# A change to a kernel

A Trainium2 kernel in raw Bass. Each change is traced through the code before it is run; then its result is given, and at the end why.

## The inputs

From the reference program:

~~~python
D_MODEL = 1024
BATCH = 1
SEQ = 512
DEPTH = 2
GRID_W = 64
N_MEM = 256
HEAD_DIM = 64
N_BRANCH = 4
BRANCH_WIDTH = D_MODEL // N_BRANCH
IN_WIDTH = 9 * BRANCH_WIDTH
RET_HEADS = BRANCH_WIDTH // HEAD_DIM
RET_CHUNK = 128
ROPE_THETA = 10000.0
POOL_WINDOWS = (2, 4, 8, 16)
POOL_GROUPS = len(POOL_WINDOWS)
POOL_GROUP_DIM = BRANCH_WIDTH // POOL_GROUPS
NA_HEADS = BRANCH_WIDTH // HEAD_DIM
NA_WIN_ROWS = 8
NA_WIN_COLS = 16
NA_QBLOCK_COLS = 16
NA_KBLOCK_COLS = 2 * NA_QBLOCK_COLS
MEM_HEADS = BRANCH_WIDTH // HEAD_DIM
FF_HIDDEN = -(-8 * D_MODEL // (3 * 256)) * 256
NEG_INF = -1e30
EPS = 1e-6
MEM_LEN = 256
NORM_EPS = 1e-6
BLOCK = 128
SWA_HEADS = 8
SWA_KV_HEADS = 2
SWA_WINDOW = 128
MLA_HEADS = 8
MLA_Q_RANK = 384
MLA_KV_RANK = 256
MLA_NOPE_DIM = 64
MLA_ROPE_DIM = 32
MLA_V_DIM = 64
A_Q = SWA_HEADS * HEAD_DIM
A_KV = SWA_KV_HEADS * HEAD_DIM
EVEN_IN = A_Q + 2 * A_KV + MLA_Q_RANK + MLA_KV_RANK + MLA_ROPE_DIM
DIL_HEADS = D_MODEL // HEAD_DIM
X_HEADS = 4
def setup_inputs(seed=0):
    out = dict(first_inputs(seed))
    for name, value in second_inputs(seed + 1).items():
        if name != "x":
            out[name + "_2"] = value
    return out
def setup_inputs(seed=0):
    import zlib
    import numpy as np
    out = dict(_drawn_inputs(seed))
    spreads = {}
    factors = {'norm_mem_g': 8.0,
     'ret_norm_g': 6.57,
     'pool_scale': 4.115,
     'na_q_norm_g': 8.0,
     'na_k_norm_g': 8.0,
     'na_rpb': 8.0,
     'mem_q_norm_g': 8.0,
     'mem_k_norm_g': 8.0,
     'norm_ffn_g': 2.91,
     'l0_mix_norm_2': 8.0,
     'l0_sinks_2': 64.0,
     'l0_q_norm_2': 8.0,
     'l0_kv_norm_2': 8.0,
     'l0_x_norm_2': 8.0,
     'l0_mem_norm_2': 8.0,
     'l0_ffn_norm_2': 8.0,
     'l1_mix_norm_2': 8.0,
     'l1_x_norm_2': 8.0,
     'l1_mem_norm_2': 8.0,
     'l1_ffn_norm_2': 25.116,
     'final_norm_2': 7.848}
    for name, (base, spread) in spreads.items():
        noise = np.random.default_rng([zlib.crc32(name.encode()), seed]).standard_normal(out[name].shape)
        drawn = base * np.exp(spread * noise) if base else spread * noise
        out[name] = __import__('jax').numpy.asarray(drawn.astype(out[name].dtype))
    for name, factor in factors.items():
        out[name] = (out[name] * factor).astype(out[name].dtype)
    return out
~~~

## The kernel

This version passes the check below. Parts that the changes do not touch are left out, as marked.

~~~python
from contextlib import ExitStack, contextmanager
import numpy as np
import concourse.bass as bass
from concourse import mybir
F32 = mybir.dt.float32
F32R = mybir.dt.float32r
I32 = mybir.dt.int32
ACT = mybir.ActivationFunctionType
ALU = mybir.AluOpType
AX_X = mybir.AxisListType.X
P = 128
D = 1024
# ... lines 13 to 15 left out
KT = D // P
# ... lines 17 to 29 left out
RW, RA, RD = 4, 4, 2
RR = 2
COLS = {}
def _columns():
    at = 0
# ... lines 35 to 39 left out
    for name, n in (("b0_mix", 8), ("b0_qn", 3), ("b0_kvn", 2), ("b0_x", 8), ("b0_mem", 8), ("b0_ffn", 8),
                    ("b0_sink", 8), ("b1_mix", 8), ("b1_x", 8), ("b1_mem", 8), ("b1_ffn", 8), ("final", 8),
# ... lines 42 to 62 left out
CREDIT = {"pd_done": RD, "sq_used": 2, "acc_part": 2, "qk_full": 2, "e_full": 0, "pv_done": 2}
SAME = {"wsplit": "cdone", "sx_full": "acc_part", "hi_full": "split_full", "sq_full": "sq_used", "mrg_full": "mrg"}
class Counts:
# ... lines 66 to 70 left out
    def take(self, name):
        i = self.n.get(name, 0)
        self.n[name] = i + 1
        return i
    def at(self, name, i):
        return i + 1 + CREDIT.get(name, 0) + self.loop.get(SAME.get(name, name), 0)
    def last(self, name):
        return self.at(name, self.n.get(name, 0) - 1)
    def bank(self, i):
        return i % RA, i // RA + 2 + self.loop.get("banks", 0)
# ... lines 81 to 83 left out
    def repeat(self, eng, times, per):
# ... lines 85 to 87 left out
        with eng.Fori(0, times) as i:
            for name, k in per.items():
                self.loop[name] = old.get(name, 0) + i * k
            self.loop["banks"] = old.get("banks", 0) + i * (per.get("pa_done", 0) // RA)
            assert per.get("pa_done", 0) % RA == 0
            yield i
        for name in set(self.n) | set(per):
            went = self.n.get(name, 0) - first.get(name, 0)
            assert went == per.get(name, 0), (name, went, per.get(name, 0))
            self.n[name] = first.get(name, 0) + went * times
        for name in self.given:
            self.given[name] += (self.given[name] - given.get(name, 0)) * (times - 1)
# ... lines 100 to 102 left out
        self.ins, self.order = ins, order
    def then_inc(self, sem, by):
        self.ins.then_inc(sem, by)
        self.order.last, self.order.item = sem, None
        self.order.count(sem)
    def release(self, pa_done, i):
        self.ins.then_inc(pa_done[i % RA], 1)
        self.order.last, self.order.item = pa_done[i % RA], i
class InOrder:
    def __init__(self, eng, counts, nc):
        self.eng, self.counts, self.last, self.item = eng, counts, None, None
        self.vector, self.scalar = nc.vector, nc.scalar
    def count(self, sem):
        given = self.counts.given
        given[sem.name] = given.get(sem.name, 0) + 1
    def give(self, sem):
        self.eng.sem_inc(sem, 1)
        self.count(sem)
    def wait(self):
        if self.last and self.item is not None:
            self.eng.wait_ge(self.last, self.counts.bank(self.item)[1])
        elif self.last:
            c, name = self.counts, self.last.name
            self.eng.wait_ge(self.last, c.given[name] + CREDIT.get(name, 0) + c.loop.get(SAME.get(name, name), 0))
# ... lines 127 to 129 left out
    def tensor_tensor(self, *args):
        self.wait()
        return Signalled(self.vector.tensor_tensor(*args), self)
# ... lines 133 to 291 left out
def schedule(ph, after=()):
    n = len(ph.tiles)
    total = ph.pairs * n
    for s in range(0, total + 4, 2):
        p, a = divmod(s, n)
        if s < total:
            if a == 0:
                todo = ph.prepare(p + 1) if p + 1 < ph.pairs else list(after)
                share = BESIDE.get(len(todo))
# ... lines 301 to 310 left out
def build(nc, dram):
    ctx = ExitStack()
    with ctx:
        def sb(name, shape, dt=F32):
            return ctx.enter_context(nc.sbuf_tensor(name, shape, dt))
        def sem(name):
            return ctx.enter_context(nc.semaphore(name))
        x = sb("x_res", [P, KT, S])
        h_hi, h_lo = sb("h_hi", [P, KT, S], F32R), sb("h_lo", [P, KT, S], F32R)
# ... lines 320 to 329 left out
        pair2 = sb("pair2", [P, 2, S])
# ... lines 331 to 342 left out
        ident, blockones, ones, swap64, swap96 = (mats[:, k] for k in range(5))
# ... lines 344 to 350 left out
        acc = qs[:, 1]
# ... lines 352 to 360 left out
        mean, correction = pair2[:, 0], pair2[:, 1]
# ... lines 362 to 374 left out
        pa = [ctx.enter_context(nc.psum_tensor(f"pa{i}", [P, S], F32)) for i in range(RA)]
        pd = [ctx.enter_context(nc.psum_tensor(f"pd{i}", [P, S], F32)) for i in range(RD)]
        po = [ctx.enter_context(nc.psum_tensor(f"po{i}", [P, S], F32)) for i in range(2)]
# ... lines 378 to 396 left out
        t_full, hi_full, split_full = sem("t_full"), sem("hi_full"), sem("split_full")
# ... lines 398 to 410 left out
        sx_full = sem("sx_full")
        acc_part = sem("acc_part")
        acc_used = sem("acc_used")
# ... lines 414 to 445 left out
                    for j in range(RR):
                        sp.wait_ge(wsplit, (i - 1) * RR + j + 1)
                        sp.dma_start(raw[:, j], dram["w"][bass.ds(i * RR + j + ahead, 1)].rearrange("a p n -> (a p) n"))\
                          .then_inc(loaded[j], 16)
            n_front = len(FRONT)
            missing = 24 + 5 * KT - n_front
            for l in range(2):
                begin = l * (LAYER - missing)
                for k, row in enumerate(FRONT):
                    load(begin + k, l * LAYER + row)
                    if l == 0 and k == 1:
                        sp.dma_start(rope[:, 0:2], dram["rope1"]).then_inc(rope_in, 16)
                straight(begin + n_front, (l + 1) * (LAYER - missing), (l + 1) * missing)
            begin = 2 * (LAYER - missing)
            for k, row in enumerate(SECOND):
                if isinstance(row, int):
                    load(begin + k, 2 * LAYER + row)
                else:
                    load_halves(begin + k, 2 * LAYER + row[0], row[1])
            straight(begin + len(SECOND), NLOADED, 2 * missing + 3)
        @block.gpsimd
        def _(pool):
            def split(i, j, first):
                pool.wait_ge(loaded[j % RR], (i * (RW // RR) + j // RR + 1) * 16)
                if not first:
                    pool.wait_ge(cdone, (i - 1) * RW + j + 1)
                pool.sem_inc(turn, 1)
                for at in (0, 512):
                    half = slice(at, at + 512)
                    ins = nc.gpsimd.tensor_scalar(w_hi[:, j, half], raw[:, j % RR, half], 1.0, 1.0, ALU.mult, ALU.mult)
                ins.then_inc(rounded, 1)
                pool.wait_ge(rounded, i * RW + j + 1)
                for at in range(0, 1024, 256):
                    part = slice(at, at + 256)
                    ins = nc.gpsimd.tensor_tensor(w_lo[:, j, part], raw[:, j % RR, part], w_hi[:, j, part].bitcast(F32),
                                                  ALU.subtract)
                ins.then_inc(wsplit, 1)
            for j in range(RW):
                split(0, j, True)
            with pool.Fori(1, NLOADED // RW) as i:
                for j in range(RW):
                    split(i, j, False)
            for j in range(NLOADED % RW):
                split(NLOADED // RW, j, False)
        @block.tensor
        def _(pe):
            n = Counts()
            mm = nc.tensor.matmul
            def next_chunk():
                c = n.take("cdone")
                pe.wait_ge(wsplit, n.at("wsplit", c))
                return c % RW
            def bank_a():
                i = n.take("pa_done")
                wait_read(pe, n, i - RA)
                return pa[i % RA]
            def bank_d():
                i = n.take("pd_done")
                pe.wait_ge(pd_done, n.free("pd_done", i, RD))
                return pd[i % RD]
            def products(out, weights, acts, first=True, last=True, hold=None, waits=None):
                k_n = len(weights)
                for k in range(k_n):
                    if waits:
                        waits(k)
                    if hold and k == k_n - 1:
                        hold()
                    (wh, wl), (ah, al) = weights[k], acts[k]
                    for e, (a, b) in enumerate(((wh, ah), (wh, al), (wl, ah))):
                        ins = mm(out, a, b, start=(first and k == 0 and e == 0),
                                 stop=(last and k == k_n - 1 and e == 2))
                return ins
            def w_tile(slot, k, wide=P, base=0):
                a = base + k * wide
                return w_hi[:, slot, a:a + wide], w_lo[:, slot, a:a + wide]
            H = (h_hi, h_lo)
            B = (b_hi, b_lo)
            MN = (mn_hi, mn_lo)
            EARLY = (mne_hi, mne_lo)
            def act_tile(src, k, cols=slice(None)):
# ... lines 526 to 536 stand in the diff
                    i = n.take("sq_used")
                    pe.wait_ge(sq_full, n.at("sq_full", i))
                    mm(bank[:, 0:width], mat, sq[:, i % 2, 0:width], start=(k == 0), stop=(k == k_n - 1))\
                        .then_inc(sq_used, 1)
            def wait_splits():
                pe.wait_ge(split_full, n.last("split_full"))
            def prepared():
                for name in ("split_full", "acc_part"):
                    n.take(name)
            def stream_norm(final=False):
# ... lines 547 to 562 stand in the diff
                wait_read(pe, n, n.qs_item[i])
                n.take("pd_full")
                mm(bank[:, :], mat, qs[:, i], start=True, stop=True).then_inc(pd_full, 1)
                return n.take("qk_full")
            n.qs_item = [0, 0]
            n.qs_n = 0
            n.ready = {}
            n.vm_item = {}
            n.cross_items = []
            n.latents = {}
            def note_qs():
                n.qs_item[n.qs_n % 2] = n.n["pa_done"] - 1
                n.qs_n += 1
            def piece(ph, p, what):
                if what in ("Cq", "Ck"):
                    linear(bank_a()).then_inc(cdone, 1)
                    if ph.kind == "cross":
                        n.cross_items = n.cross_items[-7:] + [n.n["pa_done"] - 1]
                    elif ph.kind not in ("na", "mem"):
                        note_qs()
                elif what in ("Km", "Vm"):
                    bank = bank_a()
                    if (what, p) == ("Km", 0):
                        pe.wait_ge(split_full, n.last("split_full"))
                    linear(bank, MN, width=MEM).then_inc(cdone, 1)
                    n.vm_item[p] = n.n["pa_done"] - 1 if what == "Vm" else n.vm_item.get(p)
                elif what == "Tm":
                    bank = bank_a()
                    n.take("pa_full")
                    wait_read(pe, n, n.vm_item[p])
                    for i in range(MT):
                        ins = nc.tensor.transpose(bank[:, P * i:P * i + P],
                                                  turned[:, MEM * p + P * i:MEM * p + P * i + P], ident)
                    ins.then_inc(pa_full, 1)
                elif what in ("D", "X", "Dl"):
                    pass
                elif what in ("Cp", "Z"):
                    linear(bank_a()).then_inc(cdone, 1)
                elif what == "Cv":
                    linear(bank_a()).then_inc(cdone, 1)
                    n.vt_item = n.n["pa_done"] - 1
                elif what == "Mn":
                    for _ in range(KT // 2):
                        n.take("split_full")
                    n.early = n.last("split_full")
                elif what in ("Ms", "Mk"):
                    pass
                elif what == "M":
                    bank = bank_a()
                    pe.wait_ge(latent_sq_full, 5 + KT)
                    for k in range(KT):
                        ins = mm(bank[:, 0:MEM], ones, mem_early[:, k], start=(k == 0), stop=(k == KT - 1))
                    n.take("pa_full")
                    ins.then_inc(pa_full, 1)
                elif what in ("Kx", "Vx"):
                    bank = bank_a()
                    if (what, p) == ("Kx", 0):
                        pe.wait_ge(split_full, n.early)
                    linear(bank, EARLY, width=MEM).then_inc(cdone, 1)
                    n.vm_item[p] = n.n["pa_done"] - 1 if what == "Vx" else n.vm_item.get(p)
                elif what == "Tx":
                    bank = bank_a()
                    n.take("pa_full")
                    wait_read(pe, n, n.vm_item[p])
                    at = MEM * (p % 2)
                    for i in range(MT):
                        ins = nc.tensor.transpose(bank[:, P * i:P * i + P], turned[:, at + P * i:at + P * i + P], ident)
                    ins.then_inc(pa_full, 1)
                elif what == "Kr":
                    linear(bank_a()).then_inc(cdone, 1)
                    note_qs()
                elif what == "Rr":
                    rot(swap96)
                elif what in ("Qs", "Vs"):
                    pass
                elif what in ("Q", "V"):
                    k_n = 3 if what == "Q" else 2
                    bank = bank_a()
                    pe.wait_ge(latent_sq_full, 5 if what == "Q" else 2)
                    for k in range(k_n):
                        ins = mm(bank[:, :], ones, latent_sq[k], start=(k == 0), stop=(k == k_n - 1))
# ... lines 644 to 650 left out
                elif what == "U":
                    pe.wait_ge(split_full, n.latents["NV"])
                    s = next_chunk()
                    for i in range(ST):
                        bank = bank_a()
                        ins = products(bank[:, :], [(b_hi[:, 6 + k, P * i:P * i + P], b_lo[:, 6 + k, P * i:P * i + P])
                                                    for k in range(2)], [w_tile(s, k, 512) for k in range(2)])
# ... lines 658 to 662 left out
                elif what == "A":
# ... lines 664 to 667 left out
                    ins = linear(bank_a(), B, 4, 0, slot=n.half_slot, w_0=4 * (p % 2))
# ... lines 669 to 686 left out
                elif what == "Cm":
# ... lines 688 to 690 left out
                    for j in range(2):
                        ins = linear(bank_a(), H, 3, 4, slot=s, w_0=3 * j)
# ... lines 693 to 695 left out
                    linear(bank_a(), B, 2, 6, slot=s, w_0=6).then_inc(cdone, 1)
# ... lines 697 to 704 left out
            def run(steps):
                base, two = {}, []
                for what, ph, p, a in steps:
# ... lines 708 to 712 left out
                    if what == "S":
# ... lines 714 to 730 left out
                        mm(bank[:, 0:kn * P], lhs, keys[:, c0:c0 + kn * P], start=True, stop=True)\
# ... lines 732 to 741 left out
                    elif what == "O":
                        g = n.take("pv_done")
                        bank = po[p % 2]
# ... lines 745 to 757 left out
                        for dst, val, prob, k in order:
                            ins = mm(dst, val, prob, start=(k == 0), stop=(k == kn - 1))
# ... lines 760 to 765 left out
            def retention():
                item = {}
                for i in range(2 * ST + 1):
                    if i < 2 * ST:
# ... lines 770 to 772 left out
                        for j in range(2):
# ... lines 774 to 777 left out
                            mm(bank[:, :], kbuf[r, p, P * kt:P * kt + P], qbuf[r, p], start=True, stop=True)\
# ... lines 779 to 781 left out
                    if i >= 1:
# ... lines 783 to 786 left out
                        for j in range(2):
                            n.take("pv_done")
                            a = 512 * p + kt * P + HD * j
                            mm(po[p][HD * j:HD * j + HD, :], vbuf[:, a:a + HD], sm[:, 2 * ((i - 1) % 2) + j],
# ... lines 791 to 799 left out
            def pool_products():
                for m in range(2):
# ... lines 802 to 804 left out
                    for j in range(2):
                        r = slice(HD * j, HD * j + HD)
                        ins = mm(bank[r, :], poolw[r, m], qs[r, m], start=True, stop=True)
                    ins.then_inc(pool_out, 1)
                    n.take("split_full")
            def residual(src, k_n=KT, prepare=False, each=False):
                split = n.last("split_full")
                if not each:
                    pe.wait_ge(split_full, split - 1)
                per = {"cdone": 4, "pd_done": 4}
                if prepare:
                    per.update(split_full=4, acc_part=4)
                with n.repeat(pe, 2, per):
                    for m in range(4):
                        waits = (lambda k: pe.wait_ge(split_full, split - KT + 1 + k)) if each and m == 0 else None
                        linear(bank_d(), src, k_n, hold=lambda: pe.wait_ge(split_full, split), waits=waits)\
# ... lines 821 to 823 left out
            def ffn(last=False, memory_next=False):
                stream_norm()
                for number, g in enumerate(GROUPS):
# ... lines 827 to 844 left out
                    if ends and last:
                        for _ in range(KT):
                            n.take("acc_part")
            def gates():
# ... lines 849 to 855 left out
                for m in range(KT):
                    s = next_chunk()
                    for b in range(4):
                        ins = linear(bank_d(), B, 2, 2 * b, slot=s, w_0=2 * b)
# ... lines 860 to 869 left out
            def memory_root():
                square_sum(KT, ones, MEM)
            def memory(ph):
# ... lines 873 to 876 left out
                split = n.last("split_full")
                item = {}
                n.cross_items.clear()
                for what, m in steps:
# ... lines 881 to 883 left out
                    if (what, m) == ("V", 0):
                        pe.wait_ge(split_full, split)
                    if what == "V":
                        linear(bank_a(), MN, width=MEM).then_inc(cdone, 1)
# ... lines 888 to 896 left out
                    else:
                        linear(bank_a(), MN, width=MEM).then_inc(cdone, 1)
# ... lines 899 to 903 left out
            for l in range(2):
# ... lines 905 to 910 left out
                assert n.n.get("pd_done", 0) % RD == 0
# ... lines 912 to 928 left out
            def half_residual():
                split = n.last("split_full")
                pe.wait_ge(split_full, split - 1)
                for c in range(4):
                    s = next_chunk()
                    for m in range(2):
                        ins = linear(bank_d(), B, 4, 4, slot=s, w_0=4 * m,
                                     hold=lambda: pe.wait_ge(split_full, split))
# ... lines 937 to 956 left out
        def _(act):
# ... lines 958 to 963 left out
            def full_a(by_chunk, sums=False):
# ... lines 965 to 967 left out
                elif sums:
                    for _ in range(sums):
                        k = n.take("summed")
# ... lines 971 to 974 left out
            def take_a(out, fn=ACT.Copy, by_chunk=True, view=None, **kw):
# ... lines 976 to 978 left out
                src = pa[i % RA][:, :] if view is None else view(pa[i % RA])
                f(out, src, fn, **kw).release(pa_done, i)
                return i
            def square(src, width=S):
                i = n.take("sq_used")
                act.wait_ge(sq_used, n.free("sq_used", i, 2))
                f(sq[:, i % 2, 0:width], src, ACT.Square).then_inc(sq_full, 1)
            def root(out, size, width=S, k_n=1):
                i = full_a(False, k_n)
                f(out, pa[i % RA][:, 0:width], ACT.Ln, bias=epst[:, 0:1], scale=1.0 / size).release(pa_done, i)
# ... lines 989 to 991 left out
            def hi(dst, src, scale=1.0):
                n.take("split_full")
                f(dst, src, ACT.Copy, scale=scale).then_inc(hi_full, 1)
            def hi_t(dst, width=S):
                g = n.take("t_full")
                act.wait_ge(t_full, n.at("t_full", g))
                hi(dst, t[:, g % 2, 0:width])
            def exact_root(out, i, width=S, kept=mean, size=D):
                f(kept[:, 0:width], pa[i % RA][:, 0:width], ACT.Identity, bias=epst[:, 0:1], scale=1.0 / size)\
                    .release(pa_done, i)
                wait_read(act, n, i)
                chain(f(out, kept[:, 0:width], ACT.Ln))
                n.take("rs_full")
                f(out, out, ACT.Exp, scale=-0.5).then_inc(rs_full, 1)
            def memory_root(rm):
# ... lines 1007 to 1010 left out
                if n.n.get("qk_full"):
# ... lines 1012 to 1018 left out
            def stream_norm():
                i = n.take("pa_done")
                act.wait_ge(acc_used, n.at("acc_used", n.take("acc_used")))
                root_and_square(rx[:, :], pair2[:, 1], pa[i % RA][:, :], 1.0 / D)
            def tile_of(buf, m):
                return buf[:, m] if isinstance(m, int) else buf[:, bass.ds(m, 1)].rearrange("p a n -> p (a n)")
            def prepare(m, name=None):
                i = n.take("acc_part")
# ... lines 1027 to 1029 left out
                act.wait_ge(acc_part, n.free("acc_part", i, 2))
                f(pair2[:, i % 2], x[:, m], ACT.Square).then_inc(sx_full, 1)
# ... lines 1032 to 1046 left out
            def head_root(user, width=S):
# ... lines 1048 to 1052 left out
                root_and_square(pair2[:, g % 2, 0:width], head_mean[g % 2][:, 0:width], pa[i % RA][:, 0:width], 1.0 / HD,
# ... lines 1054 to 1057 left out
            def piece(ph, p, what):
                if what in ("Cq", "Ck"):
                    scale = {"dil": 0.125, "swa": 0.125}.get(ph.kind, 1.0) if what == "Cq" else 1.0
# ... lines 1061 to 1139 left out
                elif what == "Cm":
# ... lines 1141 to 1150 left out
                    order.give(kcopy)
# ... lines 1152 to 1156 left out
            def run(steps):
                banks = 0
                for what, ph, p, a in steps:
# ... lines 1160 to 1170 left out
                    if what == "S":
                        if (p, a) == (0, 0):
                            n.first_pv, n.first_m = n.n.get("pv_done", 0), n.n.get("e_full", 0)
# ... lines 1174 to 1176 left out
                        src = pd[banks % RD][:, 0:kn * P] if bare else pr[:, g % 5, 0:kn * P]
                        banks += 1
                        ins = f(pr[:, g % 5, 0:kn * P], src, ACT.Exp, bias=nm[:, g % 4:g % 4 + 1],
# ... lines 1180 to 1190 left out
                    elif what == "O":
                        o = n.take("pv_done")
                        if a == tiles - 1:
                            act.wait_ge(pv_done, n.at("pv_done", o))
                            if ph.kind == "na":
                                hi(by_column_group(b_hi[:, ph.out + p]),
                                   po[p % 2][:, :].rearrange("p (g r c) -> p g r c", r=ROWS, c=GC))
                            else:
                                hi(b_hi[:, ph.out + p], po[p % 2][:, :])
# ... lines 1200 to 1216 left out
            def beside_ret(what, p):
                if what in ("Z", "X"):
                    piece(RET, p, what)
                elif what == "Es":
                    act.wait_ge(pv_done, n.at("pv_done", n.ret_end[p]))
                    square(po[p][:, :])
# ... lines 1223 to 1265 left out
            def gates(l):
# ... lines 1267 to 1278 left out
                for m in range(KT):
# ... lines 1280 to 1286 left out
                    hi(m_hi[:, m], po[m % 2][:, :])
# ... lines 1288 to 1306 left out
            def load(dst, src, s):
                act.dma_start(dst, src).then_inc(s, 16)
# ... lines 1309 to 1376 left out
                half_residual(f"b{l}_ffn")
                ffn(None if l else "b1_mix")
            load(tabs[:], dram["tabs"][:, 0:512], aux_in[5])
            cross_and_ffn(0)
            stream_norm()
            attention(Phase("dil", 8, 0))
            load_mem("mem2")
            residual(True, "b1_x")
            cross_and_ffn(1)
            stream_norm()
            for k in range(KT):
                act.wait_ge(t_full, n.at("t_full", n.take("t_full")))
                act.dma_start(dram["out"][k], mrg[:, k]).then_inc(out_in, 16)
            act.wait_ge(out_in, 16 * KT)
        @block.vector
        def _(dve):
            n = Counts()
            v = InOrder(dve, n, nc)
            def chain(ins):
                ins.then_inc(dc, 1)
                dve.wait_ge(dc, n.at("dc", n.take("dc")))
            def full_d(by_chunk):
                i = n.take("pd_done")
                if by_chunk:
                    dve.wait_ge(cdone, n.last("cdone"))
                else:
                    dve.wait_ge(pd_full, n.at("pd_full", n.take("pd_full")))
                return i
            def to_t(make, width=S):
                g = n.take("t_full")
                make(t[:, g % 2, 0:width]).then_inc(t_full, 1)
                return g
            def lo(dst, src, hi_tile):
                g = n.take("split_full")
                dve.wait_ge(hi_full, n.at("hi_full", g))
                v.tensor_tensor(dst, src, hi_tile.bitcast(F32), ALU.subtract).then_inc(split_full, 1)
            def lo_t(k, g, dst=None, width=S):
                d_lo, d_hi = dst or (b_lo, b_hi)
                lo(d_lo[:, k], t[:, g % 2, 0:width], d_hi[:, k])
            def wait_root():
                dve.wait_ge(rs_full, n.at("rs_full", n.take("rs_full")))
            def scaled(out, src, gain, r):
                return v.scalar_tensor_tensor(out, src, gain, r, ALU.mult, ALU.mult)
            def exact_root(r, width=S, kept=mean, step=correction, end=None):
                wait_root()
                a, c = kept[:, 0:width], step[:, 0:width]
                chain(v.scalar_tensor_tensor(c, r, -0.5, a, ALU.mult, ALU.mult))
                chain(v.tensor_tensor(c, c, r, ALU.mult))
                ins = v.scalar_tensor_tensor(r, c, 1.5, r, ALU.add, ALU.mult)
                if end:
                    ins.then_inc(end, 1)
                else:
                    chain(ins)
            def memory_root(rm):
                exact_root(rm, MEM, end=rm_full)
            def memory_norm(name):
                dve.wait_ge(aux_in[6], 16 * (n.take("mem_in") + 1))
                for k in range(KT):
                    g = n.take("split_full")
                    dve.wait_ge(hi_full, n.at("hi_full", g))
                    v.scalar_tensor_tensor(mn_lo[:, k], mraw[:, k], col(name, k), mn_hi[:, k].bitcast(F32), ALU.mult,
                                           ALU.subtract).then_inc(split_full, 1)
            def of_memory(dst, rm):
                n.take("cdone")
                dve.wait_ge(cdone, n.last("cdone"))
                i = n.take("pa_done")
                v.tensor_tensor(dst, pa[i % RA][:, 0:MEM], rm, ALU.mult).release(pa_done, i)
            def stream_norm():
                i = n.take("pa_done")
                n.take("acc_used")
                wait_root()
                v.scalar_tensor_tensor(pair2[:, 0], pa[i % RA][:, :], -0.5 / D, pair2[:, 1], ALU.mult, ALU.mult)\
                    .release(pa_done, i)
                chain(v.scalar_tensor_tensor(rx[:, :], pair2[:, 0], 1.5, rx[:, :], ALU.add, ALU.mult))
            def clear_sum():
                chain(v.memset(po[0][:, :], D * EPS / P))
            def prepare(m, name, split=True):
                if split:
                    g = n.take("split_full")
                    dve.wait_ge(hi_full, n.at("hi_full", g))
# ... lines 1457 to 1466 stand in the diff
                i = n.take("pa_done")
                n.take("late")
                v.tensor_tensor(dst, pa[i % RA][:, :], rx[:, :], ALU.mult).then_inc(late, 1)
            def rooted(dst, grouped=False, scale=None):
                n.take("cdone")
                dve.wait_ge(cdone, n.last("cdone"))
                i = n.take("pa_done")
                src, root = pa[i % RA][:, :], rx[:, :]
                if grouped:
                    src, root = by_column_group(src), by_column_group(root)
                    dst = dst.rearrange("p (g r c) -> p g r c", r=ROWS, c=GC)
                if scale is None:
                    ins = v.tensor_tensor(dst, src, root, ALU.mult)
                else:
                    ins = v.scalar_tensor_tensor(dst, src, scale, root, ALU.mult, ALU.mult)
                ins.release(pa_done, i)
            def roped(out, rows, tables, width=S, with_root=True, parts=pair2):
                n.take("qk_full")
                q = n.take("roped") % 2
                wait_read(dve, n, n.qs_item[q])
                v.tensor_tensor(parts[:, 0], qs[:, q], rope[:, tables], ALU.mult).then_inc(dc, 1)
                c = n.at("dc", n.take("dc"))
                i = full_d(False)
                v.tensor_tensor(parts[:, 1], pd[i % RD][:, :], rope[:, tables + 1], ALU.mult).then_inc(pd_done, 1)
                dve.wait_ge(dc, c)
                dve.wait_ge(pd_done, n.at("pd_done", i))
                if not with_root:
                    return v.tensor_tensor(out, parts[rows, 0], parts[rows, 1], ALU.add)
                chain(v.tensor_tensor(parts[rows, 0], parts[rows, 0], parts[rows, 1], ALU.add))
                return v.tensor_tensor(out, parts[rows, 0], rx[rows, :], ALU.mult)
            n.qs_item = [0, 0]
            n.qs_n = 0
            def note_a(k=1, is_qs=False):
                for _ in range(k):
                    n.take("pa_done")
                if is_qs:
                    n.qs_item[n.qs_n % 2] = n.n["pa_done"] - 1
                    n.qs_n += 1
            def head_normed(out, gain, width=S):
                n.take("qk_full")
                g, i = n.take("root"), n.take("pa_done")
                wait_root()
                chain(scaled(out, out, gain, pair2[:, g % 2, 0:width]))
                better_root(i, g, width)
                v.scalar_tensor_tensor(out, rope[:, 3, 0:width], 1.5, out, ALU.subtract, ALU.mult).then_inc(qk_full, 1)
            def better_root(i, g, width=S):
                v.scalar_tensor_tensor(rope[:, 3, 0:width], pa[i % RA][:, 0:width], HD * EPS, head_mean[g % 2][:, 0:width],
                                       ALU.add, ALU.mult).release(pa_done, i)
            def piece(ph, p, what):
                if what in ("Cq", "Ck"):
                    if ph.kind in ("na", "mem"):
                        rooted(qbuf[:, ph.q_slot(p, 0)] if what == "Cq" else kbuf[:, ph.k_slot(p, 0)],
                               ph.kind == "na")
                    elif ph.kind == "cross":
                        rooted(qbuf[:, p], scale=float(P) ** -0.5)
                    else:
                        n.take("cdone")
                        note_a(1, True)
                elif what == "Cv":
                    rooted(turned, ph.kind == "na")
                elif what == "Km":
                    of_memory(kbuf[:, p, 0:MEM], rm_a)
                elif what == "Vm":
                    of_memory(turned[:, MEM * p:MEM * p + MEM], rm_a)
                elif what == "Tm":
                    note_a()
                elif what in ("Dl", "X"):
                    pass
                elif what == "D":
                    decay_table(p)
                elif what == "Cp":
                    for _ in range(2):
                        chain(next(n.pool))
                    rooted(flat(p, 0, S))
                    n.pool_item.append(n.n["pa_done"] - 1)
                elif what == "Tv":
                    note_a(2 if ph.kind == "na" else 1)
                elif what == "Rq":
                    if ph.kind == "mla":
                        roped(qbuf[0:96, ph.q_slot(p, 0)], slice(0, 96), 2, with_root=False).then_inc(qk_full, 1)
                    else:
                        roped(qbuf[:, ph.q_slot(p, 0)], slice(0, P), 0, with_root=ph.kind != "dil",
                              parts=t if ph.kind == "ret" else pair2).then_inc(qk_full, 1)
                elif what == "Rq2":
                    roped(qbuf[0:96, ph.q_slot(p, 1)], slice(0, 96), 2, with_root=False).then_inc(qk_full, 1)
                elif what == "Rk":
                    roped(kbuf[:, ph.k_slot(p, 0)], slice(0, P), 0, with_root=ph.kind != "dil",
                          parts=t if ph.kind == "ret" else pair2).then_inc(qk_full, 1)
# ... lines 1555 to 1614 left out
                elif what == "A":
# ... lines 1616 to 1621 left out
                    v.tensor_tensor(x[:, p], x[:, p], pa[i % RA][:, :], ALU.add).release(pa_done, i)
# ... lines 1623 to 1634 left out
            def run(steps):
                gs = {}
                for what, ph, p, a in steps:
# ... lines 1638 to 1642 left out
                    if what == "S":
                        g = gs[ph.kind, p, a] = n.take("m_full")
                        d = full_d(False)
                        src = pd[d % RD][:, 0:w]
# ... lines 1647 to 1656 left out
                        if ph.kind in ("mem", "cross"):
                            v.tensor_reduce(m, src, AX_X, ALU.max, negate=True).then_inc(m_full, 1)
                        else:
                            least = nsink[:, p + 4 * j:p + 4 * j + 1] if ph.kind == "swa" else 3.0e38
                            v.tensor_tensor_reduce(dst, src, bias, -1.0, least, ALU.add, ALU.min, m)\
                                .then_inc(pd_done, 1)
                            dve.wait_ge(pd_done, n.at("pd_done", d))
                            v.give(m_full)
                    elif what == "N":
# ... lines 1666 to 1668 left out
                        if ph.kind in ("mem", "cross"):
                            v.give(pd_done)
                        if ph.kind == "swa":
                            chain(v.tensor_tensor(ls[:, one], ls[:, one], es[:, one], ALU.add))
# ... lines 1673 to 1677 left out
                    elif what == "O":
                        o = n.take("pv_done")
                        if a == len(ph.tiles) - 1:
                            mine, high, low = po[p % 2][:, :], b_hi[:, ph.out + p], b_lo[:, ph.out + p]
# ... lines 1682 to 1717 left out
            def beside_ret(l, what, p):
# ... lines 1719 to 1727 left out
                elif what == "E":
                    g = n.take("root")
                    r = pair2[:, g % 2]
                    wait_root()
                    chain(scaled(r, po[p][:, :], col(f"a{l}_ret", p), r))
# ... lines 1733 to 1739 left out
            def pool_steps(l):
# ... lines 1741 to 1744 left out
                acc = [kbuf[:, 2:4].rearrange("p a n -> p (a n)"), qbuf[:, 2:4].rearrange("p a n -> p (a n)")]
                low, high = slice(0, HD), slice(HD, P)
                for m in range(2):
                    def run_(dst, a, b, s0, s1, src, rows=slice(0, P)):
                        return v.tensor_tensor(dst[rows, 16 + a:16 + b], src(rows, a + s0, b + s0),
                                               src(rows, a + s1, b + s1), ALU.add)
                    base = lambda rows, a, b: flat(m, a, b, rows)
                    two = lambda rows, a, b: acc[0][rows, 16 + a:16 + b]
                    four = lambda rows, a, b: acc[1][rows, 16 + a:16 + b]
                    wait_read(dve, n, n.pool_item[m])
                    yield run_(acc[0], -7, S + 7, -1, 0, base)
                    if m == 0:
                        yield run_(acc[1], 0, S, -1, 1, two, high)
                    else:
                        yield run_(acc[1], -6, S + 6, -1, 1, two)
                        yield run_(acc[0], -4, S + 4, -2, 2, four)
                        yield run_(acc[1], 0, S, -4, 4, two, high)
                    done = ((low, acc[0]), (high, acc[1]))
                    for rows, src in done:
                        yield v.tensor_tensor(src[rows, 16:16 + S], src[rows, 16:16 + S], count[rows, m], ALU.mult)
                    for rows, src in done:
                        yield v.tensor_tensor(qs[rows, m], src[rows, 16:16 + S], flat(m, 0, S, rows), ALU.subtract)
# ... lines 1767 to 1769 left out
                    v.give(pool_full)
            def pool_parts(l):
                for m in range(2):
# ... lines 1773 to 1779 left out
                    v.give(split_full)
            def xtile(m):
                return x[:, m] if isinstance(m, int) else x[:, bass.ds(m, 1)].rearrange("p a n -> p (a n)")
            def add_x(m, by_chunk=True):
# ... lines 1784 to 1787 left out
                v.tensor_tensor(xtile(m), xtile(m), pd[d % RD][:, :], ALU.add).then_inc(pd_done, 1)
                dve.wait_ge(pd_done, n.at("pd_done", d))
                n.take("x_full")
                v.give(x_full)
            def residual(name=None, split=True):
                if name:
                    clear_sum()
                    for m in range(KT):
                        add_x(m)
                        prepare(m, name, split)
# ... lines 1798 to 1802 left out
            def ffn(next_name, between=None, beside=None):
                stream_norm()
                for number, g in enumerate(GROUPS):
# ... lines 1806 to 1839 left out
                    residual(next_name if number == len(GROUPS) - 1 else None, next_name != "final")
            def gates(l):
# ... lines 1842 to 1847 left out
                for m in range(KT):
# ... lines 1849 to 1851 left out
                    merged = po[m % 2][:, :]
                    for b in range(4):
# ... lines 1854 to 1856 left out
                        if b in (1, 2):
                            chain(v.tensor_tensor(merged, merged, gate[b], ALU.add))
                        elif b == 3:
                            v.tensor_tensor(merged, merged, gate[b], ALU.add).then_inc(mrg_full, 1)
# ... lines 1861 to 1886 left out
            dve.sem_inc(acc_part, 2)
# ... lines 1888 to 1895 left out
            def angles(which):
# ... lines 1897 to 1905 left out
                for is_sin in range(2):
                    yield chain(v.tensor_scalar(mrg[:, 6], mrg[:, 5], 1.0 / two_pi, 0.0 if is_sin else 0.25,
                                                ALU.mult, ALU.add))
                    yield chain(v.tensor_scalar(mrg[:, 6], mrg[:, 6], magic, None, ALU.add))
                    yield chain(v.tensor_scalar(mrg[:, 6], mrg[:, 6], magic, None, ALU.subtract))
                    yield chain(v.scalar_tensor_tensor(mrg[:, 7], mrg[:, 6], -c1, mrg[:, 5], ALU.mult, ALU.add))
                    yield chain(v.scalar_tensor_tensor(mrg[:, 7], mrg[:, 6], -c2, mrg[:, 7], ALU.mult, ALU.add))
                    yield chain(v.scalar_tensor_tensor(mrg[:, 7], mrg[:, 6], -c3, mrg[:, 7], ALU.mult, ALU.add))
                    yield chain(v.tensor_scalar(mrg[:, 7], mrg[:, 7], 0.0 if is_sin else float(np.pi / 2), 3.1415925,
                                                ALU.add, ALU.min))
# ... lines 1916 to 1973 left out
            def cross_and_ffn(l):
# ... lines 1975 to 1978 left out
                ffn("final" if l else "b1_mix")
# ... lines 1980 to 1988 left out
            for k in range(KT):
                n.take("t_full")
                scaled(mrg[:, k], x[:, k], col("final", k), rx[:, :]).then_inc(t_full, 1)
# ... lines 1992 to 2000 left out
    out, at = [], 0
# ... lines 2002 to 2010 left out
def _stream(a):
    zero = np.zeros((P, 1024), np.float32)
    out = []
    for l in range(2):
        rq, rk, rv, rg, pv, nq, nk, nv, mq = (_chunks(w) for w in np.split(a["w_in"][l], 9, axis=1))
        mk, mv = (_chunks(w) for w in np.split(a["w_mem_kv"][l], 2, axis=1))
# ... lines 2017 to 2027 left out
    def cross(l):
        k, v = np.split(a[f"l{l}_w_xkv_2"], 2, axis=1)
# ... lines 2030 to 2056 left out
    wq, wk, wv = np.split(a["l1_w_qkv_2"], 3, axis=1)
# ... lines 2058 to 2063 left out
def _params(a):
# ... lines 2065 to 2083 left out
    put("final", a["final_norm_2"])
# ... lines 2085 to 2154 left out
~~~

## The check

Each version is built for the chip and then run in the instruction-level simulator with its race detector on. The run must end, and the outputs must be finite and agree with the reference within bounds. A version can fail by a data race, a semaphore race, a deadlock, NaN or inf, wrong values, a read of memory that it has not written, or a refusal by the build. The simulator fills memory that was never written with NaN and refuses most reads of bytes that still belong to an earlier tile. The race detector takes semaphore waits and drains, with what follows from them, as order. Queue order serves between TensorE's matmuls and transposes, except in the row-tile case below; on another engine it does not order a compute instruction's write after an earlier compute instruction's read, whatever the distance. It also counts as data races, when nothing orders them, two engines on one PSUM bank and 32-partition quadrant, reads included; two matmuls from different row tiles of one tiling mode into one bank and quadrant; and two Pool instructions in which different Q7 cores both read or both write the same 16 partitions, the cores being counted from each operand's start partition. A wait on an engine's compute instruction covers its earlier compute instructions. Most reads of SBUF or PSUM bytes last written under another tensor's name are refused, padding included.

## Change 1, to the kernel above

~~~diff
--- before.py
+++ after.py
@@ -526,11 +526,17 @@
                 return src[0][:, k, cols], src[1][:, k, cols]
             def linear(bank, src=H, k_n=KT, k_0=0, width=S, slot=None, w_0=0, hold=None, waits=None):
                 s = next_chunk() if slot is None else slot
-                if n.norm_ends:
-                    hold, n.norm_ends = n.norm_ends, None
-                return products(bank[:, 0:width], [w_tile(s, w_0 + k) for k in range(k_n)],
-                                [act_tile(src, k_0 + k) for k in range(k_n)], hold=hold, waits=waits)
-            n.norm_ends = None
+                split, n.late_split = n.late_split, None
+                if split:
+                    def waits(k):
+                        if k >= k_n - 3:
+                            pe.wait_ge(split_full, split - (k_n - 1 - k))
+                ins = products(bank[:, 0:width], [w_tile(s, w_0 + k) for k in range(k_n)],
+                               [act_tile(src, k_0 + k) for k in range(k_n)], hold=hold, waits=waits)
+                if split:
+                    n.sum_up()
+                return ins
+            n.late_split = None
             def square_sum(k_n, mat, width=S):
                 bank = bank_a()
                 for k in range(k_n):
@@ -547,16 +553,17 @@
                 n.take("acc_used")
                 bank = bank_a()
                 split, summed = n.last("split_full"), n.last("acc_part")
-                def end():
-                    pe.wait_ge(acc_part, summed)
-                    mm(bank[:, :], ones, acc, start=True, stop=True).then_inc(acc_used, 1)
-                    if not final:
-                        pe.wait_ge(split_full, split)
+                last = n.n["acc_part"] - 1
+                squared = n.at("sx_full", last)
+                def sum_up():
+                    pe.wait_ge(acc_part, summed - 1)
+                    mm(bank[:, :], ones, acc, start=True, stop=False)
+                    pe.wait_ge(sx_full, squared)
+                    mm(bank[:, :], ones, pair2[:, last % 2], start=False, stop=True).then_inc(acc_used, 1)
                 if final:
-                    end()
+                    sum_up()
                 else:
-                    pe.wait_ge(split_full, split - 1)
-                    n.norm_ends = end
+                    n.late_split, n.sum_up = split, sum_up
             def rot(mat):
                 i = n.take("roped") % 2
                 bank = bank_d()
@@ -1457,10 +1464,12 @@
                     v.scalar_tensor_tensor(h_lo[:, m], x[:, m], col(name, m), h_hi[:, m].bitcast(F32), ALU.mult,
                                            ALU.subtract).then_inc(split_full, 1)
                 i = n.take("acc_part")
+                if m == KT - 1:
+                    return v.give(acc_part)
                 dve.wait_ge(sx_full, n.at("sx_full", i))
-                if m == KT - 1 and n.n.get("acc_used"):
+                if m == KT - 2 and n.n.get("acc_used"):
                     dve.wait_ge(acc_used, n.last("acc_used"))
-                v.tensor_tensor(acc if m == KT - 1 else po[0][:, :], po[0][:, :], pair2[:, i % 2], ALU.add)\
+                v.tensor_tensor(acc if m == KT - 2 else po[0][:, :], po[0][:, :], pair2[:, i % 2], ALU.add)\
                     .then_inc(acc_part, 1)
             def late_a(dst):
                 dve.wait_ge(cdone, n.last("cdone"))
~~~

### Trace

1. Hunks in order.
- `linear`: the `hold`-based `norm_ends` becomes `late_split`. Waits on `split_full` come only for k >= k_n - 3, and `n.sum_up()` is issued after the products.
- PE `stream_norm`: the matmul over `acc` waits `summed - 1`. A second matmul adds `pair2[:, last % 2]` after `sx_full`, into the same `pa` bank, and carries `acc_used`. The early `pe.wait_ge(split_full, split - 1)` goes away.
- DVE `prepare`: tile 7 only gives `acc_part`. The write of `acc` (`qs[:, 1]`) moves to tile 6.

2. Numbers. KT = 8, so one norm takes `acc_part` items 0..7 and the next takes 8..15. `last` is 7, 15 and so on, so `last % 2` is 1. ACT writes the tile 7 square by `f(pair2[:, i % 2], x[:, m], ACT.Square).then_inc(sx_full, 1)`. Its `i` is the acc_part index, so `n.at("sx_full", last)` = 8 for the first norm, the value DVE used to wait for on tile 7. The matmul reads bytes that ACT has written.

3. Does the bare increment at tile 7 overtake the add of tile 6? `give` is `self.eng.sem_inc(sem, 1)`, executed on the sequencer, which does not wait for the datapath. If it overtook, `summed - 1` (9 with the credit of 2) could be met by adds 0..5 plus the give. Between them, however, `InOrder` acts: after the add of tile 6 `self.last` is `acc_part`, and the next vector instruction calls `self.wait()`. That is the add in `add_x(7)`, or the `v.scalar_tensor_tensor` that writes `h_lo[:, 7]`. The wait is `given + CREDIT` = 7 + 2 = 9. Add 6 is thus complete before the give, and the increments are ordered. In the final norm (split False), `add_x(7)` still stands between.

4. Count bookkeeping. `give` calls `count`, so `given["acc_part"]` becomes 8, and `n.take("acc_part")` still runs before the return. ACT's `n.free("acc_part", i, 2)` for item 9 meets the give of item 7. The numbers agree.

5. The give no longer says that `pair2[:, 1]` has been read. Who writes it next? In ACT `stream_norm`, `root_and_square(rx[:, :], pair2[:, 1], ...)` comes after `act.wait_ge(acc_used, ...)`, and `acc_used` now rides on the matmul that reads `pair2`. ACT's later prepares come after that wait in its stream. DVE's `stream_norm` writes `pair2[:, 0]` after `wait_root()`, hence after ACT. `memory_root` on DVE also writes `correction` (`pair2[:, 1]`). Its place relative to a norm is in lines left out.

6. `acc` at tile 6. The wait on `acc_used` moved with it to `m == KT - 2`, so the previous norm's matmul over `acc` has ended. `v.tensor_tensor(acc, po[0], pair2[:, 0])` has one PSUM input, which is legal. Other users of `qs[:, 1]` on PE lie before the chunk whose `cdone` was waited for in `add_x`. After tile 6 nothing in the norm uses `po[0]`.

7. `sum_up` now stands after the linear that carries `cdone`. Can a reader of `cdone` overwrite `qs[:, 1]` before the `acc` matmul reads it? ACT writes `qs` only after its own `stream_norm`, which waits `acc_used`. DVE writes after `wait_root()`. Closed on both engines.

8. Accumulation. The first matmul has start=True, stop=False, and the second start=False, stop=True. The bank was taken by `bank_a()` in `stream_norm`, and the linear's bank is the next one in the ring, so no other start clears its bits. The Trainium skill's PSUM page gives clear-then-add within the written bank and quadrants, which yields the sum of both. The moving operands are F32 SBUF of [128, 512]. `acc` holds adds 0..6 with the seed from `clear_sum`, and `pair2[:, 1]` holds tile 7, so the total is right.

9. Deadlock. `sum_up` needs `acc_part` 9 and `sx_full` 8, raised by DVE and ACT before their own `stream_norm`. Neither needs this linear's `cdone` first. No cycle.

10. Products k = 0..4 now have no `split_full` wait in `linear`. k = 5 waits split - 2, k = 6 split - 1, k = 7 split. Is anything else ordering tiles 0..4? After a residual, PE's `bank_d` for m = 7 waits `pd_done` of item m - RD = 5. DVE's `add_x(5)` comes after `prepare(4)`, and `InOrder` makes each vector instruction wait for the one before. `pd_done` of add 5 therefore covers the `h_lo` writes 0..4, and each followed `hi_full`, which covers `h_hi`. The three explicit waits are exactly the remainder. `half_residual` also takes eight banks from `bank_d`; its DVE side is left out.

11. The first norm has no residual before it. What orders tiles 0..4 there? `next_chunk` waits only `wsplit`, which Pool raises, and `bank_a` waits for earlier readers. A guard could be an explicit wait, or a memory sum whose `sq_full` comes after ACT's prepares; ACT's wait for item 5 would then carry DVE's order. The PE lines at the head of `for l in range(2)` are left out, so this place cannot be decided. If no such wait exists, the result is a race on `h_hi`/`h_lo`, or a read of unwritten memory.

12. Build. `n.late_split` and `n.sum_up` are set before use. `def waits(k)` rebinds a parameter inside the `if`, which is legal Python. `n.n["acc_part"]` exists once the takes of the norm are made.

13. Weighing. No fault is established on the printed lines. The riskiest accesses are the matmuls on `h` tiles 0..4, closed after residuals by the `pd_done` wait in `bank_d`. Unseen are the start of the first norm and the place of `memory_root`. The exact fit of three explicit waits to RD = 2 speaks for a correct design, so a pass is forecast with a sizeable remainder for a race at the first norm.

Verdict before the run: it passes the check (chance of passing: 60 in 100).

### Result

The version read memory that it had not written, or went out of bounds.

~~~text
RuntimeError: Attempt to read data for sbuf tensor h_hi (id: 7) accessed memory that's uninitialized
~~~

## Trying a fix

Step 11 found it: the message's `h_hi` is read at the first norm, where no `pd_done` wait covers tiles 0..4 and `k >= k_n - 3` skips their waits. A repair must order every tile. With the condition dropped, tile k waits for `split - 7 + k`.

~~~diff
--- before.py
+++ after.py
@@ -530,6 +530,5 @@
                 if split:
                     def waits(k):
-                        if k >= k_n - 3:
-                            pe.wait_ge(split_full, split - (k_n - 1 - k))
+                        pe.wait_ge(split_full, split - (k_n - 1 - k))
                 ins = products(bank[:, 0:width], [w_tile(s, w_0 + k) for k in range(k_n)],
                                [act_tile(src, k_0 + k) for k in range(k_n)], hold=hold, waits=waits)
~~~

With eight tiles the waits run from `split - 7` to `split`, so each `h_hi` and `h_lo` tile is written before its products, at the first norm too. No count moves, and no wait exceeds `split`, which the old code also awaited, so a deadlock is unlikely. The remaining risk is a fault hidden so far: the new matmul reads `pair2[:, 1]`, and the place of `memory_root` is not printed. Chance of passing: 77 in 100.

The patched version passed the check.

The run confirms that waits for tiles 0 to 4 were missing; that the read fell in the first norm is an inference from left-out lines. The patch cures the fault on the checked kernel (the patched version was not run on a chip). It gives up the thinning of the waits: after a residual those for tiles 0 to 4 repeat order that `bank_d` already brings. Tile k waits for `split - 7 + k` only where `k_n` is 8.

## Why change 1 failed

What decides the case is in the code, and the Trainium skill's architecture overview gives the ground: engines run in parallel and synchronise only through semaphores, so PE's reads of `h_hi` need a wait that covers ACT's writes.

Before the change, `stream_norm` issued `pe.wait_ge(split_full, split - 1)` ahead of the linear, and `end` waited for `split` before the last tile. On a chip, stale SBUF bytes could enter the products (not run).

The trace in hindsight. Step 11 asked the right question, namely what orders tiles 0 to 4 in the first norm, and even named a read of unwritten memory. It then left the place open. Step 13 filled the gap with design intent: "The exact fit of three explicit waits to RD = 2 speaks for a correct design". That fit shows only that the residual case was considered.

The printed code already leaned the other way. The removed `pe.wait_ge(split_full, split - 1)` stood in every norm but the final one, and its printed replacement for tiles 0 to 4, the `pd_done` wait in `bank_d`, belongs to a residual. The printed Pool code, `split(0, j, True)`, waits for `loaded` and `rounded` but not for ACT, so `wsplit` carries no order for `h_hi`.

The counts in steps 2 to 4 and 10 hold on recount: in the first norm `summed - 1` is 9 and `squared` is 8, and tiles 5 to 7 are the ones waited for. No run pointed to a second fault: the patched version passed with the rest of the change in place.

To carry over. When an explicit wait is thinned because another wait, such as one in a bank ring, already implies part of it, check that this other wait stands before every call that reaches the thinned code, above all the first one, where no earlier pass through the ring may have happened.
